# A change to a kernel

A Trainium2 kernel in raw Bass. Each change is traced through the code before it is run; then its result is given, and at the end why.

## The inputs

From the reference program:

~~~python
D_MODEL = 1024
BATCH = 1
SEQ = 512
DEPTH = 2
RMS_EPS = 1e-6
NEG_INF = -1e30
Q_BLOCK = 128
GLA_HEADS = 4
GLA_DK = 64
GLA_DV = 128
GLA_GATE_RANK = 16
GLA_TAU = 16.0
GLA_CHUNK = 64
DSA_HEADS = 4
DSA_HEAD_DIM = 64
IDX_HEADS = 8
IDX_DIM = 32
DSA_TOPK = 256
MLA_HEADS = 4
MLA_Q_RANK = 192
MLA_KV_RANK = 128
MLA_NOPE_DIM = 64
MLA_ROPE_DIM = 32
MLA_V_DIM = 64
MLA_QK_DIM = MLA_NOPE_DIM + MLA_ROPE_DIM
ROPE_THETA = 10000.0
D_FF = 4 * D_MODEL
GLA_WIDTH = GLA_HEADS * GLA_DV
DSA_WIDTH = DSA_HEADS * DSA_HEAD_DIM
MLA_WIDTH = MLA_HEADS * MLA_V_DIM
D_MIX = GLA_WIDTH + DSA_WIDTH + MLA_WIDTH
IN_SPLITS = (
    GLA_HEADS * GLA_DK,
    GLA_HEADS * GLA_DK,
    GLA_WIDTH,
    GLA_WIDTH,
    GLA_GATE_RANK,
    DSA_WIDTH,
    DSA_WIDTH,
    DSA_WIDTH,
    IDX_HEADS * IDX_DIM,
    IDX_DIM,
    IDX_HEADS,
    MLA_Q_RANK,
    MLA_KV_RANK,
    MLA_ROPE_DIM,
)
D_IN = sum(IN_SPLITS)
kernel_name = "hybrid_gla_dsa_mla_parallel_heads"
def setup_inputs(seed: int = 0) -> dict:
    key = jax.random.key(seed)
    ks = jax.random.split(key, 24)
    f32 = jnp.float32
    def dense(k, shape, fan_in, scale=1.0):
        return jax.random.normal(k, shape, f32) * (scale * fan_in ** -0.5)
    def gain(k, shape):
        return 1.0 + 0.02 * jax.random.normal(k, shape, f32)
    res_scale = (2 * DEPTH) ** -0.5
    return {
        "x": jax.random.normal(ks[0], (BATCH, SEQ, D_MODEL), f32),
        "attn_norm": gain(ks[1], (DEPTH, D_MODEL)),
        "w_in": dense(ks[2], (DEPTH, D_MODEL, D_IN), D_MODEL),
        "gla_gate_up": dense(ks[3], (DEPTH, GLA_GATE_RANK, GLA_HEADS * GLA_DK), GLA_GATE_RANK),
        "gla_gate_bias": 0.1 * jax.random.normal(ks[4], (DEPTH, GLA_HEADS * GLA_DK), f32),
        "gla_out_norm": gain(ks[5], (DEPTH, GLA_HEADS, GLA_DV)),
        "dsa_q_norm": gain(ks[6], (DEPTH, DSA_HEAD_DIM)),
        "dsa_k_norm": gain(ks[7], (DEPTH, DSA_HEAD_DIM)),
        "dsa_out_norm": gain(ks[8], (DEPTH, DSA_HEADS, DSA_HEAD_DIM)),
        "mla_q_latent_norm": gain(ks[9], (DEPTH, MLA_Q_RANK)),
        "mla_kv_latent_norm": gain(ks[10], (DEPTH, MLA_KV_RANK)),
        "mla_w_uq": dense(ks[11], (DEPTH, MLA_Q_RANK, MLA_HEADS * MLA_QK_DIM), MLA_Q_RANK),
        "mla_w_ukv": dense(ks[12], (DEPTH, MLA_KV_RANK, MLA_HEADS * (MLA_NOPE_DIM + MLA_V_DIM)), MLA_KV_RANK),
        "mla_q_norm": gain(ks[13], (DEPTH, MLA_QK_DIM)),
        "mla_k_norm": gain(ks[14], (DEPTH, MLA_QK_DIM)),
        "mla_out_norm": gain(ks[15], (DEPTH, MLA_HEADS, MLA_V_DIM)),
        "w_out": dense(ks[16], (DEPTH, D_MIX, D_MODEL), D_MIX, res_scale),
        "mlp_norm": gain(ks[17], (DEPTH, D_MODEL)),
        "w_up": dense(ks[18], (DEPTH, D_MODEL, D_FF), D_MODEL),
        "w_down": dense(ks[19], (DEPTH, D_FF, D_MODEL), D_FF, res_scale),
    }
def setup_inputs(seed=0):
    import zlib
    import numpy as np
    out = dict(_drawn_inputs(seed))
    spreads = {}
    factors = {'gla_gate_bias': 3.843,
     'gla_out_norm': 6.698,
     'dsa_q_norm': 6.673,
     'dsa_k_norm': 6.726,
     'dsa_out_norm': 6.32,
     'mla_q_latent_norm': 7.266,
     'mla_kv_latent_norm': 4.711,
     'mla_q_norm': 6.879,
     'mla_k_norm': 7.346,
     'mla_out_norm': 5.911,
     'mlp_norm': 3.119}
    for name, (base, spread) in spreads.items():
        noise = np.random.default_rng([zlib.crc32(name.encode()), seed]).standard_normal(out[name].shape)
        drawn = base * np.exp(spread * noise) if base else spread * noise
        out[name] = __import__('jax').numpy.asarray(drawn.astype(out[name].dtype))
    for name, factor in factors.items():
        out[name] = (out[name] * factor).astype(out[name].dtype)
    return out
~~~

## The kernel

This version passes the check below. Parts that the changes do not touch are left out, as marked.

~~~python
from contextlib import ExitStack
import numpy as np
import concourse.bass as bass
from concourse import mybir
F32 = mybir.dt.float32
F32R = mybir.dt.float32r
ALU = mybir.AluOpType
ACT = mybir.ActivationFunctionType
P = 128
T = 512
D = 1024
KB = D // P
TB = T // P
# ... lines 14 to 18 left out
GLA_H, GLA_DK, GLA_DV, RANK, TAU, CHUNK = 4, 64, 128, 16, 16.0, 64
H, DH = 4, 64
IDX_H, IDX_D = 8, 32
MIXED = [0, 1, 2, 3, 6, 7, 4, 5]
TOPK = min(256, T // 4)
SEL_AT = {1: 0, 2: 2 * P, 3: 5 * P, 4: 9 * P}
Q_RANK, KV_RANK, NOPE, ROPE = 192, 128, 64, 32
QK = NOPE + ROPE
NCHUNK = T // CHUNK
# ... lines 28 to 30 left out
UNITS = ["iq0", "iq1", "small", "dv", "dv", "dv", "cq", "ckv", "dq0", "dq1", "dk0", "dk1",
         "gq0", "gq1", "gk0", "gk1", "gg0", "gg1", "gg2", "gg3", "gv", "gv", "gv", "gv"]
N_IN = len(UNITS)
# ... lines 34 to 48 left out
C_BLK = C_ID + P
# ... lines 50 to 61 left out
    def at(self, layer, k):
        return self.sem, layer * self.per + (self.start + k + 1)
N_ATT = 2 * H * TB
LEAD, LAG, PLANES = 3, 2, 4
PAIR = 2 * TB
# ... lines 67 to 69 left out
TURNING = ["gs0"] + [f"lg{j}" for j in range(LEAD)]
for _j in range(N_ATT):
    TURNING += [f"lg{_j + LEAD}"] if _j + LEAD < N_ATT else []
    TURNING += [f"gs{SCORE_SLOT[_j]}"] if _j in SCORE_SLOT else []
    TURNING += [f"gst{STAT_SLOT[_j]}"] if _j in STAT_SLOT else []
USES = (
    [("iq0", 0), ("xstat", 6), ("iq1", 1), ("rcol", 7), ("small", 0),
     ("dv0", 4), ("dv1", 5), ("dv2", 6), ("dv3", 7), ("cq", 1), ("glr", 6)]
    + [(f"rel{i}", 2 + i % 2) for i in range(3 * IDX_H)]
    + [("ckv", 0), ("gz0", 4), ("gz1", 5), ("dq0", 1), ("cqst", 6), ("ckvst", 7)]
    + [("dq1", 0), ("dqst0", 2), ("mq0", 4), ("dk0", 1), ("mqst0", 6), ("mrot0", 7)]
    + [("dqst1", 3), ("mq1", 5), ("dk1", 0), ("mqst1", 6), ("mrot1", 7), ("dkst0", 2), ("mq2", 4)]
    + [("gq0", 1), ("mqst2", 6), ("mrot2", 7), ("dkst1", 3), ("mq3", 5)]
    + [("gq1", 0), ("mqst3", 6), ("mrot3", 7), ("krot", 2), ("mk0", 4)]
    + [("gk0", 1), ("mkst0", 6), ("mk1", 5), ("gk1", 0), ("mkst1", 7), ("mk2", 4)]
    + [("gg0", 1), ("mkst2", 6), ("mk3", 5), ("gg1", 0), ("mkst3", 7), ("mv0", 4)]
    + [("gg2", 1), ("mv1", 5), ("ketr0", 2), ("ketr1", 3), ("gg3", 0)]
    + [("gv0", 4), ("gv1", 5), ("gv2", 6), ("gv3", 7)]
    + [("inc00", 4), ("inc01", 5), ("inc10", 6), ("inc11", 7)]
    + [(name, (2, 3, 6)[i % 3]) for i, name in enumerate(TURNING)]
    + [(f"go{h}", 7 * (h % 2)) for h in range(GLA_H)]
    + [(f"pt{j}", 4 + j % 2) for j in range(N_ATT)]
    + [(f"ao{b}", 1 - b % 2) for b in range(2 * H // 2)]
    + [(f"aost{b}", 7) for b in range(2 * H // 2)]
    + [(f"out{d}", 4 + d % 2) for d in range(KB)] + [("mstat", 6)]
)
NO_FILL = ("ao0", "ao1", "ao2", "ao3")
class Banks:
    def __init__(self, ctx, nc):
        self.place, self.per, self.fills = {}, [0] * 8, [0] * 8
# ... lines 100 to 108 left out
    def filled(self, l, name):
        b, _, k = self.place[name]
        return self.fill[b], l * self.fills[b] + (k + 1)
    def vacant(self, l, name):
        b, k, _ = self.place[name]
        return self.free[b], l * self.per[b] + (k + 1)
    def freed(self, l, name):
        b, k, _ = self.place[name]
        return self.free[b], l * self.per[b] + (k + 2)
    def on_fill(self, name):
        return self.fill[self.place[name][0]], 1
    def on_read(self, name):
        return self.free[self.place[name][0]], 1
# ... lines 122 to 127 left out
def build_trunk(nc, x_in, stream, params, consts, out):
    with ExitStack() as ctx:
# ... lines 130 to 143 left out
        xgh, xh0 = place("xgh", [P, KB, T], F32R)
        xgl, xl0 = place("xgl", [P, KB, T], F32R)
        raw, _ = place("raw", [P, 2, 1024])
        wh, _ = place("wh", [P, 2, 1024], F32R)
        wl, _ = place("wl", [P, 2, 1024], F32R)
        gqp, g0 = place("gqp", [P, GLA_H, T])
        kinv, _ = place("kinv", [P, 2, T])
        ke, ke0 = place("ke", [P, 2, TB, 256])
        gvt, _ = place("gvt", [P, TB, GLA_H * GLA_DV])
        e1, _ = place("e1", [P, 2, T])
# ... lines 154 to 166 left out
        st, _ = place("st", [P, NCHUNK, 2, GLA_DV], at=a0)
# ... lines 168 to 187 left out
        rcol, _ = place("rcol", [P, TB])
# ... lines 189 to 196 left out
        blk = con[:, C_BLK:C_BLK + P]
# ... lines 198 to 207 left out
        B = Banks(ctx, nc)
# ... lines 209 to 226 left out
        zeroed = S("zeroed", 6)
# ... lines 228 to 247 left out
        mix_ready = S("mix_ready", KB)
# ... lines 249 to 285 left out
        def _(pool):
# ... lines 287 to 301 left out
            with pool.Fori(0, DEPTH) as l:
                pool.wait_ge(*x_ready.at(l, -1))
                alone(pool)
                pool.memset(ikp[:], 0.0).then_inc(zeroed.sem, 1)
                pool.memset(dqp[:], 0.0).then_inc(zeroed.sem, 1)
                pool.memset(gqp[:], 0.0).then_inc(zeroed.sem, 1)
                pool.wait_ge(*lo_ready.at(l, POOL_LOW[0] + AHEAD - 1))
                for u in POOL_LOW:
# ... lines 310 to 312 left out
                    if u == 7:
                        pool.wait_ge(*B.filled(l, "rel23"))
                        alone(pool)
                        pool.memset(sct[:], 0.0).then_inc(zeroed.sem, 1)
                    if u == 19:
                        pool.wait_ge(*B.filled(l, "mv1"))
                        alone(pool)
                    if u in (19, 21):
                        pool.memset(ke[:, (u - 19) // 2], 0.0).then_inc(zeroed.sem, 1)
# ... lines 322 to 325 left out
                def add_share(g, d):
                    pool.wait_ge(dn_freed[d % 2].sem, l * 16 + g * 4 + (d // 2 + 2))
                    pool.tensor_tensor(x[:, d], x[:, d], rsb[:, d % 2], ALU.add).then_inc(x_ready.sem, 1)
# ... lines 329 to 337 left out
        def _(pe):
            def weights_ready(l, u):
                pe.wait_ge(*lo_ready.at(l, u))
            def n_block(k):
                return slice(k * P, (k + 1) * P)
            def feature_unit(l, u, name, act_h, act_l, order=range(KB), before=None):
                s = u % 2
                weights_ready(l, u)
                pe.wait_ge(*B.vacant(l, name))
                bank = B[name]
                order = list(order)
                for n, k in enumerate(order):
                    if before is not None:
                        before(k)
                    wk_h, wk_l = wh[:, s, n_block(k)], wl[:, s, n_block(k)]
                    last = n == len(order) - 1
                    pe.matmul(bank[:], wk_l, act_h[:, k], start=(n == 0), stop=False)
                    pe.matmul(bank[:], wk_h, act_h[:, k], start=False, stop=False)
                    m = pe.matmul(bank[:], wk_h, act_l[:, k], start=False, stop=last)
                m.then_inc(*B.on_fill(name))
            def token_units(l, u0, blocks, width, stem):
                for i, (ka, kb) in enumerate(blocks):
# ... lines 360 to 362 left out
                    for tb in range(TB):
                        bank = B[f"{stem}{tb}"]
                        if i == 0:
                            pe.wait_ge(*B.vacant(l, f"{stem}{tb}"))
                        for k in range(ka, kb):
# ... lines 368 to 371 left out
                            last = k == KB - 1
# ... lines 373 to 375 left out
                        if i == len(blocks) - 1 and tb < TB - 1:
                            m.then_inc(*B.on_fill(f"{stem}{tb}"))
                    if i == len(blocks) - 1:
                        m.then_inc(*B.on_fill(f"{stem}{TB - 1}"))
                    else:
                        m.then_inc(token_spent.sem, 1)
            def stat(l, name, lhsT, rhs, rows=P):
                pe.wait_ge(*nsq_ready.at(l, norm_index(name)))
                pe.wait_ge(*B.vacant(l, name))
                pe.matmul(B[name][0:rows, :], lhsT, rhs, start=True, stop=True).then_inc(*B.on_fill(name))
            def sq_of(name):
                return sqb[:, norm_index(name) % 2]
            pe.wait_ge(*ones_ready.at(0, 0))
            with pe.Fori(0, DEPTH) as l:
# ... lines 390 to 393 left out
                def total(name, half):
                    pe.wait_ge(*sq_summed.at(l, half * KB + KB - 1))
                    pe.wait_ge(*B.vacant(l, name))
                    pe.matmul(B[name][:], ones[:], lnb[:], start=True, stop=True).then_inc(*B.on_fill(name))
                def mla_q(h):
                    name = f"mq{h}"
                    pe.wait_ge(*nrs_used.at(l, 0))
                    pe.wait_ge(*B.vacant(l, name))
# ... lines 402 to 404 left out
                    pe.matmul(B[name][0:QK], par[0:64, c:c + QK], cqn[0:64, 1], start=False, stop=True)\
                        .then_inc(*B.on_fill(name))
                def mla_q_rest(h):
                    stat(l, f"mqst{h}", ones[0:QK, 0:QK], sq_of(f"mqst{h}")[0:QK], QK)
                    pe.wait_ge(*qg_ready.at(l, h))
                    pe.wait_ge(*B.vacant(l, f"mrot{h}"))
                    alone(pe)
                    pe.matmul(B[f"mrot{h}"][64:QK], con[64:QK, C_ROT:C_ROT + ROPE], tf[64:QK, h % 2],
                              start=True, stop=True).then_inc(*B.on_fill(f"mrot{h}"))
                def mla_k(h):
                    name = f"mk{h}"
                    pe.wait_ge(*nrs_used.at(l, 1))
                    pe.wait_ge(*B.vacant(l, name))
                    c = W_UKV + h * (NOPE + DH)
                    pe.matmul(B[name][0:NOPE], par[:, c:c + NOPE], ckvn[:], start=True, stop=True)\
                        .then_inc(*B.on_fill(name))
                def mla_k_stat(h):
# ... lines 422 to 424 left out
                    pe.wait_ge(*B.vacant(l, name))
                    pe.matmul(B[name][0:QK], ones[0:NOPE, 0:QK], sq_of(name)[0:NOPE], start=True, stop=False)
                    pe.matmul(B[name][0:QK], ones[64:QK, 0:QK], cqn[64:QK, 1], start=False, stop=True)\
                        .then_inc(*B.on_fill(name))
                def mla_v(i):
                    name = f"mv{i}"
                    pe.wait_ge(*B.vacant(l, name))
# ... lines 432 to 436 left out
                    m.then_inc(*B.on_fill(name))
# ... lines 438 to 445 left out
                pe.wait_ge(*B.vacant(l, "rcol"))
                for tb in range(TB):
                    m = pe.transpose(B["rcol"][:, tb * P:(tb + 1) * P], rb[:, tb * P:(tb + 1) * P], ident)
                m.then_inc(*B.on_fill("rcol"))
# ... lines 450 to 454 left out
                pe.wait_ge(*B.vacant(l, "glr"))
# ... lines 456 to 458 left out
                m.then_inc(*B.on_fill("glr"))
                pe.wait_ge(*B.freed(l, "iq1"))
                pe.wait_ge(*ik_ready.at(l, 3))
                for i, (qb, h) in enumerate(REL):
                    pe.wait_ge(*B.vacant(l, f"rel{i}"))
                    n = (qb + 1) * P
                    pe.matmul(B[f"rel{i}"][:, 0:n], iqT[:, h // 4, qb * P:(qb + 1) * P], ikp[:, h % 4, 0:n],
                              start=True, stop=True).then_inc(*B.on_fill(f"rel{i}"))
                unit(7)
                pe.wait_ge(*B.freed(l, "glr"))
                for pr in range(2):
                    pe.wait_ge(*B.vacant(l, f"gz{pr}"))
                    pe.matmul(B[f"gz{pr}"][:], par[0:RANK, W_GATE + pr * P:W_GATE + (pr + 1) * P], glrs[:],
                              start=True, stop=True).then_inc(*B.on_fill(f"gz{pr}"))
                unit(8)
                pe.wait_ge(*nsq_ready.at(l, 0))
                pe.wait_ge(*B.vacant(l, "cqst"))
                pe.matmul(B["cqst"][:], ones[:], sqb[:, 0], start=True, stop=False)
                pe.matmul(B["cqst"][:], ones[0:64, :], lnb[0:64], start=False, stop=True)\
                    .then_inc(*B.on_fill("cqst"))
# ... lines 479 to 497 left out
                pe.wait_ge(*B.vacant(l, "krot"))
                alone(pe)
                pe.matmul(B["krot"][64:QK], con[64:QK, C_ROT:C_ROT + ROPE], kT[64:QK, 2],
                          start=True, stop=True).then_inc(*B.on_fill("krot"))
# ... lines 502 to 514 left out
                unit(18)
                mla_v(1)
                for pr in range(2):
                    pe.wait_ge(*kend_ready.at(l, pr))
                    pe.wait_ge(*B.vacant(l, f"ketr{pr}"))
                    for tb in range(TB):
                        m = pe.transpose(B[f"ketr{pr}"][:, tb * P:(tb + 1) * P],
                                         tf[:, pr, tb * P:(tb + 1) * P], ident)
# ... lines 523 to 542 stand in the diff
                    pe.wait_ge(*B.vacant(l, f"gs{h}"))
                    for tb in range(TB):
                        tk = slice(tb * P, (tb + 1) * P)
                        m = pe.matmul(B[f"gs{h}"][:, tk], kinv[:, h // 2, tk], gqp[:, h, tk], start=True, stop=True)
                    m.then_inc(*B.on_fill(f"gs{h}"))
                def gla_out(h):
                    name = f"go{h}"
                    pe.wait_ge(*B.vacant(l, name))
# ... lines 551 to 553 left out
                    for tb in range(TB):
                        pe.matmul(B[name][:, tb * P:(tb + 1) * P], gvt[:, tb, h * GLA_DV:(h + 1) * GLA_DV],
                                  sct[:, h % 2, tb], start=True, stop=False)
                        for c in (2 * tb, 2 * tb + 1):
                            if c == 0:
                                continue
                            m = pe.matmul(B[name][:, c * CHUNK:(c + 1) * CHUNK], st[:, c, h // 2],
                                          gqp[:, h, c * CHUNK:(c + 1) * CHUNK], start=False,
                                          stop=(c % 2 == 1))
                    m.then_inc(*B.on_fill(name))
                def logits(j):
                    i = j % (H * TB)
                    h, qb = divmod(i, TB)
                    name = f"lg{j}"
                    n = (qb + 1) * P
                    pe.wait_ge(*B.vacant(l, name))
                    if j < H * TB:
# ... lines 571 to 573 left out
                    pe.matmul(B[name][:, 0:n], lhs, rhs, start=True, stop=True).then_inc(*B.on_fill(name))
                def turn(j):
                    name = f"pt{j}"
                    pe.wait_ge(*B.vacant(l, name))
                    pe.wait_ge(*pn_ready.at(l, j))
                    for kb in range(j % TB + 1):
                        m = pe.transpose(B[name][:, kb * P:(kb + 1) * P],
                                         probs(j)[:, kb * P:(kb + 1) * P], ident)
                    m.then_inc(*B.on_fill(name))
                def weigh(j):
                    h, qb = divmod(j % (H * TB), TB)
                    name = f"ao{j // PAIR}"
                    hp = h % 2
                    if j % PAIR == 0:
                        pe.wait_ge(*B.vacant(l, name))
                    pe.wait_ge(*B.freed(l, f"pt{j}"))
                    v = vm if j < H * TB else dvt
                    for kb in range(qb + 1):
                        m = pe.matmul(B[name][hp * 64:(hp + 1) * 64, qb * P:(qb + 1) * P],
                                      v[:, kb, h * DH:(h + 1) * DH], probs_t(j)[:, kb * P:(kb + 1) * P],
                                      start=(kb == 0), stop=(kb == qb))
# ... lines 595 to 603 stand in the diff
                    if j in SCORE_SLOT:
                        gla_scores(SCORE_SLOT[j])
                    if j < N_ATT:
                        turn(j)
                    if j in OUT_SLOT:
                        gla_out(OUT_SLOT[j])
                    if j >= LAG:
                        weigh(j - LAG)
# ... lines 612 to 627 stand in the diff
                    for k in range(KB):
                        if before is not None:
                            before(k)
                        pe.matmul(B.t[s][:], wl[:, s, n_block(k)], src_h[:, k], start=(k == 0), stop=False)
                        pe.matmul(B.t[s][:], wh[:, s, n_block(k)], src_h[:, k], start=False, stop=False)
                        m = pe.matmul(B.t[s][:], wh[:, s, n_block(k)], src_l[:, k], start=False, stop=(k == KB - 1))
                    m.then_inc(filled.sem, 1)
                def up_group(g, before=None):
                    with pe.Fori(0, 4) as p:
                        for s in range(2):
                            mlp_unit(s, [(lo_ready.sem, l * N_UNIT + g * 16 + p * 2 + (N_IN + N_OUT + s + 3)),
                                         (up_freed[s].sem, l * 16 + g * 4 + p + 1),
                                         (dn_freed[s].sem, l * 16 + g * 4 + 1)],
                                     xmh, xml, up_filled[s], before if s == 0 else None)
                def down_group(g):
# ... lines 643 to 647 left out
                    with pe.Fori(0, 4) as p:
                        for s in range(2):
                            mlp_unit(s, [(lo_ready.sem, l * N_UNIT + g * 16 + p * 2 + (N_IN + N_OUT + 8 + s + 3)),
# ... lines 651 to 667 left out
        def _(act):
# ... lines 669 to 672 left out
            def split(s, loads):
                act.wait_ge(raw_loaded[s], 16 * loads)
                act.activation(wh[:, s], raw[:, s], ACT.Copy).then_inc(hi_ready.sem, 1)
            act.preload_act_table_set("natural_log_exp_and_others")
            def gained(l, half, k, dst, g):
                act.activation(dst[:, k], x[:, k], ACT.Copy, scale=gain(g + k)).then_inc(xh_ready.sem, 1)
                if k >= 2:
                    act.wait_ge(*sq_summed.at(l, half * KB + k - 2))
# ... lines 681 to 688 left out
            with act.Fori(0, DEPTH) as l:
                links = [0]
                def link(ins):
                    links[0] += 1
                    ins.then_inc(act_chain.sem, 1)
                    act.wait_ge(*act_chain.at(l, links[0] - 1))
# ... lines 695 to 701 left out
                def query_square(h):
                    square(f"mqst{h}", B[f"mq{h}"][0:QK, :], slice(0, QK), wait=B.filled(l, f"mq{h}"))
# ... lines 704 to 707 left out
                    act.activation(tf[0:QK, h % 2], B[f"mq{h}"][0:QK, :], ACT.Copy, scale=gain(G_MQ, 0, QK))\
                        .then_inc(*B.on_read(f"mq{h}"))
                def factor(name, n, rows=P):
                    i = norm_index(name)
                    act.wait_ge(*B.filled(l, name))
                    act.wait_ge(*nrs_ready.at(l, i - 1))
                    act.activation(lnb[0:rows], B[name][0:rows, :], ACT.Ln, scale=1.0 / n, bias=eps[0:rows])\
                        .then_inc(*B.on_read(name))
# ... lines 716 to 718 left out
                def tasks(u):
                    if u == 0:
                        act.wait_ge(*B.filled(l, "xstat"))
                        act.activation(rb[:], B["xstat"][:], ACT.Ln, scale=1.0 / D, bias=eps)\
                            .then_inc(*B.on_read("xstat"))
# ... lines 724 to 732 left out
                    if u == 6:
                        act.wait_ge(*B.filled(l, "glr"))
                        act.activation(glrs[:], B["glr"][0:RANK, :], ACT.Copy).then_inc(*B.on_read("glr"))
                        for i, (qb, h) in enumerate(REL):
                            n = (qb + 1) * P
                            act.wait_ge(*B.filled(l, f"rel{i}"))
                            if i >= 2:
                                act.wait_ge(*rel_used.at(l, i - 2))
                            act.activation(sqb[:, i % 2, 0:n], B[f"rel{i}"][:, 0:n], ACT.Relu)\
                                .then_inc(*B.on_read(f"rel{i}"))
                    if u == 7:
                        for pr in range(2):
                            act.wait_ge(*B.filled(l, f"gz{pr}"))
                            bias = gain(G_BIAS + pr)
                            act.activation(tf[:, pr], B[f"gz{pr}"][:], ACT.Identity, bias=bias)
                            act.activation(e2[:, pr], B[f"gz{pr}"][:], ACT.Abs, bias=bias)\
                                .then_inc(*B.on_read(f"gz{pr}"))
# ... lines 750 to 785 left out
                    if u == 13:
                        factor("mqst3", QK, QK)
                        square("mkst0", B["mk0"][0:NOPE, :], slice(0, NOPE), wait=B.filled(l, "mk0"))
                    if 14 <= u <= 17:
                        if u < 17:
                            h = u - 13
                            square(f"mkst{h}", B[f"mk{h}"][0:NOPE, :], slice(0, NOPE), wait=B.filled(l, f"mk{h}"))
                        factor(f"mkst{u - 14}", QK, QK)
                    if u in (17, 18):
                        i = u - 17
                        act.wait_ge(*B.filled(l, f"mv{i}"))
                        act.activation(vm[:, 2 * i:2 * i + 2], B[f"mv{i}"][:].rearrange("p (t c) -> p t c", t=2), ACT.Copy)\
                            .then_inc(*B.on_read(f"mv{i}"))
# ... lines 799 to 808 left out
                    if u == 5:
                        for tb in range(2):
                            act.wait_ge(*B.filled(l, f"dv{tb}"))
                            act.wait_ge(*B.freed(l, "rcol"))
                            act.activation(dvt[:, tb], B[f"dv{tb}"][:, 0:DVW], ACT.Copy, scale=rcol[:, tb:tb + 1])\
                                .then_inc(*B.on_read(f"dv{tb}"))
                    if u == 22:
                        act.wait_ge(*zeroed.at(l, 5))
                        for pr in range(2):
                            act.wait_ge(*B.filled(l, f"ketr{pr}"))
# ... lines 819 to 821 left out
                            act.activation(ke[64:P, 1, :, cols], src[64:P], ACT.Copy).then_inc(*B.on_read(f"ketr{pr}"))
                    if u == 23:
                        for tb in range(2):
                            act.wait_ge(*B.filled(l, f"gv{tb}"))
                            act.activation(gvt[:, tb], B[f"gv{tb}"][:], ACT.Copy, scale=rcol[:, tb:tb + 1])\
                                .then_inc(*B.on_read(f"gv{tb}"))
# ... lines 828 to 830 left out
                def mix_high(j, k):
                    act.wait_ge(*mixf_ready.at(l, j))
                    act.activation(xgh[:, k], tf[:, j % 2], ACT.Copy).then_inc(mixh_ready.sem, 1)
                def exponentials(j):
                    n = (j % TB + 1) * P
# ... lines 836 to 838 left out
                def turned(j):
                    n = (j % TB + 1) * P
                    act.wait_ge(*B.filled(l, f"pt{j}"))
                    if j >= PLANES:
                        act.wait_ge(*weighed.at(l, j - PLANES))
                    act.activation(probs_t(j, n), B[f"pt{j}"][:, 0:n], ACT.Copy)\
                        .then_inc(*B.on_read(f"pt{j}"))
                def out_square(b):
                    square(f"aost{b}", B[f"ao{b}"][:], wait=weighed.at(l, PAIR * (b + 1) - 1))
                def out_mix(b):
                    factor(f"aost{b}", DH)
                    mix_high(4 + b, MIXED[4 + b])
                for j in range(LEAD - 1):
                    exponentials(j)
                for j in range(N_ATT):
                    if j + LEAD - 1 < N_ATT:
                        exponentials(j + LEAD - 1)
                    turned(j)
                    if j - 1 in OUT_SLOT:
                        h = OUT_SLOT[j - 1]
                        square(f"gst{h}", B[f"go{h}"][:], wait=B.filled(l, f"go{h}"))
                    if j in STAT_SLOT:
                        factor(f"gst{STAT_SLOT[j]}", GLA_DV)
                    if j - 1 in STAT_SLOT:
# ... lines 863 to 869 stand in the diff
                for d in range(KB):
                    next_unit(N_IN + d)
                    act.wait_ge(*B.freed(l, f"out{d}"))
                    gained(l, 1, d, xmh, G_MLP)
                def hidden_group(g):
                    with act.Fori(0, 4) as p:
                        for s in range(2):
                            act.wait_ge(up_filled[s].sem, l * 16 + g * 4 + p + 1)
# ... lines 878 to 890 left out
                for d in range(KB):
# ... lines 892 to 895 left out
                    gained(l + 1, 0, d, xgh, G_ATTN)
        @block.vector
        def _(vec):
# ... lines 899 to 902 left out
            def low_part(s, hi_wait):
                vec.wait_ge(*hi_wait)
                vec.tensor_tensor(wl[:, s], raw[:, s], wh[:, s], ALU.subtract).then_inc(lo_ready.sem, 1)
# ... lines 906 to 908 left out
            def gained_low(l, half, k, dst_h, dst_l, g):
                vec.wait_ge(*xh_ready.at(l, half * KB + k))
                vec.scalar_tensor_tensor(dst_l[:, k], x[:, k], gain(g + k), dst_h[:, k],
                                         ALU.mult, ALU.subtract).then_inc(xl_ready.sem, 1)
# ... lines 913 to 918 left out
            with vec.Fori(0, DEPTH) as l:
                links = [0]
                def link(ins):
                    links[0] += 1
                    ins.then_inc(vec_chain.sem, 1)
                    vec.wait_ge(*vec_chain.at(l, links[0] - 1))
# ... lines 925 to 927 left out
                def evacuate(name, dst, rows=slice(0, P), factor=None):
                    vec.wait_ge(*B.filled(l, name))
                    f = rb[rows] if factor is None else factor
                    vec.tensor_tensor(dst, B[name][rows, :], f, ALU.mult).then_inc(*B.on_read(name))
# ... lines 932 to 953 left out
                def dsa_queries(pr):
                    f = use_factor(f"dqst{pr}")
                    if pr == 0:
                        vec.wait_ge(*zeroed.at(l, 1))
                    for hp in range(2):
                        r = slice(64 * hp, 64 * hp + 64)
                        op = vec.scalar_tensor_tensor(dqp[r, 2 * pr + hp], dqr[r, pr], gain(G_DQ, r.start, r.stop),
                                                      f[r], ALU.mult, ALU.mult)
                    op.then_inc(nrs_used.sem, 1)
                def dsa_keys(pr):
                    f = use_factor(f"dkst{pr}")
                    vec.scalar_tensor_tensor(dkn[:, pr], dkn[:, pr], gain(G_DK), f, ALU.mult, ALU.mult)\
                        .then_inc(nrs_used.sem, 1)
                def mla_gain(h):
                    vec.wait_ge(*B.freed(l, f"mq{h}"))
                    vec.tensor_tensor(qT[64:QK, h], tf[64:QK, h % 2], cos, ALU.mult).then_inc(qg_ready.sem, 1)
                def mla_queries(h):
                    vec.wait_ge(*B.filled(l, f"mrot{h}"))
                    vec.wait_ge(*qg_ready.at(l, h))
                    after(vec.tensor_tensor(tf[64:QK, h % 2], B[f"mrot{h}"][64:QK, :], sin, ALU.mult),
                          B.on_read(f"mrot{h}")[0], B.freed(l, f"mrot{h}")[1])
                    link(vec.tensor_tensor(tf[64:QK, h % 2], tf[64:QK, h % 2], qT[64:QK, h], ALU.add))
                    f = use_factor(f"mqst{h}")
                    after(vec.tensor_tensor(qT[0:QK, h], tf[0:QK, h % 2], f[0:QK], ALU.mult),
                          nrs_used.sem, nrs_used.at(l, norm_index(f"mqst{h}"))[1])
                def mla_keys(h):
                    f = use_factor(f"mkst{h}")
                    vec.scalar_tensor_tensor(kT[0:NOPE, h], B[f"mk{h}"][0:NOPE, :], gain(G_MK, 0, NOPE), f[0:NOPE],
                                             ALU.mult, ALU.mult).then_inc(*B.on_read(f"mk{h}"))
                    vec.tensor_tensor(kT[64:QK, h], kT[64:QK, 3], f[64:QK], ALU.mult).then_inc(nrs_used.sem, 1)
                def silu(h):
                    vec.wait_ge(*gexp_ready.at(l, h))
                    link(vec.reciprocal(pb[:, h % 2], pb[:, h % 2]))
                    vec.tensor_tensor(gg[:, h], gg[:, h], pb[:, h % 2], ALU.mult).then_inc(gg_ready.sem, 1)
                def tasks(u):
                    if u == 0:
# ... lines 990 to 995 stand in the diff
                        vec.wait_ge(*zeroed.at(l, 0))
                        vec.tensor_tensor(ikp[64:96, 2], B["small"][64:96, :], rb[64:96], ALU.mult)\
                            .then_inc(ik_ready.sem, 1)
                        vec.tensor_tensor(kT[64:QK, 0], B["small"][96:P, :], rb[96:P], ALU.mult)\
                            .then_inc(*B.on_read("small"))
                        vec.wait_ge(*B.freed(l, "small"))
                        vec.tensor_scalar(kT[64:QK, 2], kT[64:QK, 0], gain(G_MK, 64, QK), None, ALU.mult)\
# ... lines 1003 to 1013 stand in the diff
                            vec.tensor_scalar(dvt[:, tb], B[f"dv{tb}"][:, 0:DVW], rcol[:, tb:tb + 1], None, ALU.mult)\
                                .then_inc(*B.on_read(f"dv{tb}"))
                        vec.wait_ge(*B.freed(l, "dv1"))
                        vec.wait_ge(*B.freed(l, "dv2"))
                        vec.wait_ge(*B.freed(l, "dv3"))
                        link(vec.tensor_scalar(iws[:], dvt[:, 1:4, H * DH:H * DH + IDX_H],
                                               float(IDX_H * IDX_D) ** -0.5, None, ALU.mult))
                    if u == 6:
                        evacuate("cq", cqn[:, 0])
                        for i, (qb, h) in enumerate(REL):
# ... lines 1024 to 1026 left out
                            after(vec.scalar_tensor_tensor(dst, sqb[:, i % 2, 0:n], iws[:, qb - 1, h:h + 1],
                                                           causal(qb) if h == 0 else dst, ALU.mult, ALU.add),
                                  rel_used.sem, rel_used.at(l, i)[1])
                    if u == 7:
                        evacuate("ckv", ckvn[:])
                        for pr in range(2):
                            vec.wait_ge(*gate_ready.at(l, pr))
                            link(vec.scalar_tensor_tensor(e1[:, pr], tf[:, pr], 0.0, e2[:, pr],
                                                          ALU.min, ALU.subtract))
                            vec.tensor_tensor_scan(tf[:, pr], con[:, C_SCAN:C_SCAN + T], e1[:, pr], 0.0,
                                                   ALU.mult, ALU.add).then_inc(decay_ready.sem, 1)
                    if u in (8, 9):
                        evacuate(f"dq{u - 8}", dqr[:, u - 8])
                    if u == 8:
                        f = use_factor("cqst")
                        vec.scalar_tensor_tensor(cqn[:, 0], cqn[:, 0], gain(G_QLAT), f, ALU.mult, ALU.mult)
                        vec.scalar_tensor_tensor(cqn[0:64, 1], cqn[0:64, 1], gain(G_QLAT + 1, 0, 64), f[0:64],
                                                 ALU.mult, ALU.mult).then_inc(nrs_used.sem, 1)
# ... lines 1045 to 1060 left out
                    if u in (12, 13):
                        pr = u - 12
                        vec.wait_ge(*exp_ready.at(l, pr))
                        vec.wait_ge(*zeroed.at(l, 2))
                        link(vec.scalar_tensor_tensor(kinv[:, pr], rb[:], GLA_DK ** -0.5, e1[:, pr],
                                                      ALU.mult, ALU.mult))
                        vec.wait_ge(*B.filled(l, f"gq{pr}"))
                        vec.tensor_tensor(gqp[0:64, 2 * pr], B[f"gq{pr}"][0:64, :], kinv[0:64, pr], ALU.mult)
                        vec.tensor_tensor(gqp[64:P, 2 * pr + 1], B[f"gq{pr}"][64:P, :], kinv[64:P, pr], ALU.mult)\
                            .then_inc(*B.on_read(f"gq{pr}"))
# ... lines 1071 to 1074 left out
                    if u == 13:
                        mla_queries(3)
                        vec.wait_ge(*B.filled(l, "krot"))
# ... lines 1078 to 1081 left out
                    if u in (14, 15):
                        pr = u - 14
                        link(vec.tensor_tensor(e2[:, pr], e2[:, pr], rb[:], ALU.mult))
                        vec.wait_ge(*B.filled(l, f"gk{pr}"))
                        vec.tensor_tensor(kinv[:, pr], B[f"gk{pr}"][:], e2[:, pr], ALU.mult)\
                            .then_inc(*B.on_read(f"gk{pr}"))
                        vec.wait_ge(*B.freed(l, f"gk{pr}"))
                        dec = e1[:, pr].rearrange("p (c t) -> p c t", t=CHUNK)[:, :, CHUNK - 1:CHUNK]
                        vec.tensor_tensor(tf[:, pr].rearrange("p (c t) -> p c t", t=CHUNK),
                                          kinv[:, pr].rearrange("p (c t) -> p c t", t=CHUNK),
                                          dec.to_broadcast([P, NCHUNK, CHUNK]), ALU.mult)\
# ... lines 1093 to 1099 left out
                    if u == 23:
                        for tb in range(2, TB):
                            vec.wait_ge(*B.filled(l, f"gv{tb}"))
                            vec.tensor_scalar(gvt[:, tb], B[f"gv{tb}"][:], rcol[:, tb:tb + 1], None, ALU.mult)\
                                .then_inc(*B.on_read(f"gv{tb}"))
# ... lines 1105 to 1107 left out
                done = 0
                for u in range(N_IN):
                    if u not in POOL_LOW:
                        low_part(u % 2, hi_ready.at(l, u + AHEAD))
                    tasks(u)
                    select_steps(done, per_slot.get(u, 0))
                    done += per_slot.get(u, 0)
                assert done == steps
# ... lines 1116 to 1140 stand in the diff
                        vec.wait_ge(*B.filled(l, f"go{h - 2}"))
                    src = B[f"gs{h}"][:].rearrange("p (t c) -> p t c", t=TB)
                    for hp in range(2):
                        r = slice(64 * hp, 64 * hp + 64)
                        m = con[r, C_GM:C_GM + CHUNK].unsqueeze(1).to_broadcast([64, TB, CHUNK])
                        op = vec.tensor_tensor(sct[r, h % 2, :, r], src[r, :, r], m, ALU.mult)
                    op.then_inc(*B.on_read(f"gs{h}"))
                def mix(j, name, bank, g, gate=None):
                    f = use_factor(name)
                    op = vec.scalar_tensor_tensor(tf[:, j % 2], B[bank][:], gain(g), f, ALU.mult, ALU.mult)
                    op.then_inc(*B.on_read(bank))
# ... lines 1152 to 1154 left out
                    else:
                        vec.tensor_tensor(tf[:, j % 2], tf[:, j % 2], gg[:, gate], ALU.mult)\
                            .then_inc(mixf_ready.sem, 1)
                    vec.sem_inc(nrs_used.sem, 1)
                def mix_low(j):
                    vec.wait_ge(*mixh_ready.at(l, j))
                    vec.tensor_tensor(xgl[:, MIXED[j]], tf[:, j % 2], xgh[:, MIXED[j]], ALU.subtract)\
                        .then_inc(mix_ready.sem, 1)
                def mask_max(j):
                    qb = j % TB
                    n = (qb + 1) * P
                    scale = (QK if j < H * TB else DH) ** -0.5
                    mask = scores_of(qb) if j >= H * TB and qb >= 1 else causal(qb)
                    vec.wait_ge(*B.filled(l, f"lg{j}"))
                    if j >= PLANES:
                        vec.wait_ge(*B.filled(l, f"pt{j - PLANES}"))
                    alone(vec)
                    vec.tensor_tensor_reduce(probs(j, n), B[f"lg{j}"][:, 0:n], mask, -scale, 3.4e38,
                                             ALU.add, ALU.min, nb[:, j:j + 1]).then_inc(*B.on_read(f"lg{j}"))
                def normalise(j):
                    n = (j % TB + 1) * P
                    vec.wait_ge(*p_ready.at(l, j))
                    link(vec.reciprocal(rinv[:, j:j + 1], rsum[:, j:j + 1]))
                    vec.tensor_scalar(probs(j, n), probs(j, n), rinv[:, j:j + 1], None, ALU.mult)\
# ... lines 1179 to 1187 stand in the diff
                        normalise(j + 1)
                    if j + LEAD < N_ATT:
                        mask_max(j + LEAD)
                    if j - 1 in SCORE_SLOT:
                        masked_scores(SCORE_SLOT[j - 1])
                    if j - 1 in STAT_SLOT:
                        h = STAT_SLOT[j - 1]
# ... lines 1195 to 1203 stand in the diff
                vec.wait_ge(*lo_ready.at(l, N_IN + AHEAD - 1))
                for d in range(KB):
                    low_part(d % 2, hi_ready.at(l, N_IN + d + AHEAD))
                    vec.wait_ge(*B.filled(l, f"out{d}"))
                    vec.tensor_tensor(x[:, d], x[:, d], B[f"out{d}"][:], ALU.add).then_inc(*B.on_read(f"out{d}"))
                    gained_low(l, 1, d, xmh, xml, G_MLP)
                def hidden_group(g):
                    with vec.Fori(0, 4) as p:
                        for s in range(2):
                            vec.wait_ge(hh_ready.sem, l * 32 + g * 8 + p * 2 + (s + 1))
                            vec.tensor_tensor(sqb[:, s], tf[:, s], tf[:, s], ALU.mult).then_inc(hid_ready.sem, 1)
# ... lines 1215 to 1217 left out
                            low_part(s, (hi_ready.sem, l * N_UNIT + g * 16 + p * 2 + (N_IN + N_OUT + AHEAD + 1 + s)))
                def share(g, p, s):
                    vec.wait_ge(dn_filled[s].sem, l * 16 + g * 4 + p + 1)
                    vec.wait_ge(x_ready.sem, l * 32 + g * 8 + p * 2 + (7 + s))
                    vec.tensor_tensor(rsb[:, s], B.t[s][:], rb[:], ALU.mult).then_inc(dn_freed[s].sem, 1)
                    low_part(s, (hi_ready.sem, l * N_UNIT + g * 16 + p * 2 + (N_IN + N_OUT + 8 + AHEAD + 1 + s)))
# ... lines 1224 to 1226 left out
                vec.wait_ge(*B.filled(l, "mstat"))
                vec.tensor_scalar(rb[:], B["mstat"][:], 1.0 / D, EPS, ALU.mult, ALU.add).then_inc(*B.on_read("mstat"))
# ... lines 1229 to 1308 left out
def constant_block():
# ... lines 1310 to 1320 left out
    half = ROPE // 2
# ... lines 1322 to 1344 left out
~~~

## The check

Each version is built for the chip and then run in the instruction-level simulator with its race detector on. The run must end, and the outputs must be finite and agree with the reference within bounds. A version can fail by a data race, a semaphore race, a deadlock, NaN or inf, wrong values, a read of memory that it has not written, or a refusal by the build. The simulator fills memory that was never written with NaN and refuses most reads of bytes that still belong to an earlier tile.

## Change 1, to the kernel above

~~~diff
--- before.py
+++ after.py
@@ -523,20 +523,6 @@
                     m.then_inc(*B.on_fill(f"ketr{pr}"))
                 unit(19)
                 token_units(l, 20, [(0, 2), (2, 4), (4, 6), (6, 8)], GLA_H * GLA_DV, "gv")
-                for tb in range(TB):
-                    pe.wait_ge(*B.freed(l, f"gv{tb}"))
-                pe.wait_ge(*B.freed(l, "ketr1"))
-                for pr in range(2):
-                    for half in range(2):
-                        name = f"inc{pr}{half}"
-                        pe.wait_ge(*B.vacant(l, name))
-                        for c in range(4 * half, min(4 * half + 4, NCHUNK - 1)):
-                            for hp in range(2):
-                                h = 2 * pr + hp
-                                m = pe.matmul(B[name][hp * 64:(hp + 1) * 64, (c % 4) * P:(c % 4 + 1) * P],
-                                              ke[:, c % 2, c // 2, h * GLA_DK:(h + 1) * GLA_DK],
-                                              gvt[:, c // 2, h * GLA_DV:(h + 1) * GLA_DV], start=True, stop=True)
-                        m.then_inc(*B.on_fill(name))
                 pe.wait_ge(*B.freed(l, "gq1"))
                 pe.wait_ge(*B.freed(l, "gk1"))
                 def gla_scores(h):
@@ -595,9 +581,38 @@
                     m.then_inc(weighed.sem, 1)
                 pe.wait_ge(*nrs_used.at(l, norm_index("mkst3")))
                 pe.wait_ge(*B.freed(l, "mv1"))
+                FIRST_OUT = {N_ATT - 1: (0, 2), N_ATT: (2, 4), N_ATT + 1: (4, KB - 1)}
+                def first_out(n0, n1):
+                    s = N_IN % 2
+                    if n0 == 0:
+                        weights_ready(l, N_IN)
+                        pe.wait_ge(*B.vacant(l, "out0"))
+                    for n in range(n0, n1):
+                        k = MIXED[n]
+                        pe.wait_ge(*mix_ready.at(l, n))
+                        wk_h, wk_l = wh[:, s, n_block(k)], wl[:, s, n_block(k)]
+                        pe.matmul(B["out0"][:], wk_l, xgh[:, k], start=(n == 0), stop=False)
+                        pe.matmul(B["out0"][:], wk_h, xgh[:, k], start=False, stop=False)
+                        m = pe.matmul(B["out0"][:], wk_h, xgl[:, k], start=False, stop=(n == KB - 1))
+                    if n1 == KB:
+                        m.then_inc(*B.on_fill("out0"))
                 gla_scores(0)
                 for j in range(LEAD):
                     logits(j)
+                for tb in range(TB):
+                    pe.wait_ge(*B.freed(l, f"gv{tb}"))
+                pe.wait_ge(*B.freed(l, "ketr1"))
+                for pr in range(2):
+                    for half in range(2):
+                        name = f"inc{pr}{half}"
+                        pe.wait_ge(*B.vacant(l, name))
+                        for c in range(4 * half, min(4 * half + 4, NCHUNK - 1)):
+                            for hp in range(2):
+                                h = 2 * pr + hp
+                                m = pe.matmul(B[name][hp * 64:(hp + 1) * 64, (c % 4) * P:(c % 4 + 1) * P],
+                                              ke[:, c % 2, c // 2, h * GLA_DK:(h + 1) * GLA_DK],
+                                              gvt[:, c // 2, h * GLA_DV:(h + 1) * GLA_DV], start=True, stop=True)
+                        m.then_inc(*B.on_fill(name))
                 for j in range(N_ATT + LAG):
                     if j + LEAD < N_ATT:
                         logits(j + LEAD)
@@ -612,16 +627,15 @@
                     if j in STAT_SLOT:
                         h = STAT_SLOT[j]
                         stat(l, f"gst{h}", ones[:], sq_of(f"gst{h}"))
-                    if j % PAIR == LAG + 1 and j > PAIR:
+                    if j % PAIR == LAG + 2 and j > PAIR:
                         b = j // PAIR - 1
                         stat(l, f"aost{b}", blk, sq_of(f"aost{b}"))
-                def mix_part(k):
-                    if k == MIXED[1]:
-                        stat(l, "aost3", blk, sq_of("aost3"))
-                    pe.wait_ge(*mix_ready.at(l, MIXED.index(k)))
-                for d in range(KB):
-                    feature_unit(l, N_IN + d, f"out{d}", xgh, xgl, order=MIXED,
-                                 before=mix_part if d == 0 else None)
+                    if j in FIRST_OUT:
+                        first_out(*FIRST_OUT[j])
+                stat(l, "aost3", blk, sq_of("aost3"))
+                first_out(KB - 1, KB)
+                for d in range(1, KB):
+                    feature_unit(l, N_IN + d, f"out{d}", xgh, xgl, order=MIXED)
                 def mlp_unit(s, waits, src_h, src_l, filled, before=None):
                     for w in waits:
                         pe.wait_ge(*w)
@@ -863,7 +877,7 @@
                         mix_high(STAT_SLOT[j - 1], STAT_SLOT[j - 1])
                     if j % PAIR == LAG and j > PAIR:
                         out_square(j // PAIR - 1)
-                    if j % PAIR == LAG + 2 and j > PAIR:
+                    if j % PAIR == LAG + 3 and j > PAIR:
                         out_mix(j // PAIR - 1)
                 out_square(3)
                 out_mix(3)
@@ -990,6 +1004,11 @@
                         evacuate("iq0", iqT[:, 0])
                     if u == 1:
                         evacuate("iq1", iqT[:, 1])
+                        vec.wait_ge(*B.filled(l, "rcol"))
+                        vec.tensor_copy(rcol[:].unsqueeze(2),
+                                        B["rcol"][:].rearrange("p (t c) -> p t c", t=TB)[:, :, 0:1])\
+                            .then_inc(*B.on_read("rcol"))
+                        vec.wait_ge(*B.freed(l, "rcol"))
                     if u == 2:
                         vec.wait_ge(*B.filled(l, "small"))
                         link(vec.tensor_tensor(cqn[0:64, 1], B["small"][0:64, :], rb[0:64], ALU.mult))
@@ -1003,11 +1022,6 @@
                             .then_inc(kr_ready.sem, 1)
                         vec.wait_ge(*kr_ready.at(l, 0))
                         vec.tensor_tensor(kT[64:QK, 3], kT[64:QK, 2], cos, ALU.mult).then_inc(krg_ready.sem, 1)
-                        vec.wait_ge(*B.filled(l, "rcol"))
-                        vec.tensor_copy(rcol[:].unsqueeze(2),
-                                        B["rcol"][:].rearrange("p (t c) -> p t c", t=TB)[:, :, 0:1])\
-                            .then_inc(*B.on_read("rcol"))
-                        vec.wait_ge(*B.freed(l, "rcol"))
                     if u == 5:
                         for tb in range(2, TB):
                             vec.wait_ge(*B.filled(l, f"dv{tb}"))
@@ -1116,25 +1130,6 @@
                 for qb in (3, 2, 1):
                     vec.wait_ge(*taken[qb])
                     link(vec.tensor_scalar(scores_of(qb), scores_of(qb), TAKEN * 0.5, NEG, ALU.is_gt, ALU.mult))
-                vec.wait_ge(*zeroed.at(l, 3))
-                for pr in range(2):
-                    for c in range(NCHUNK - 1):
-                        name = f"inc{pr}{c // 4}"
-                        inc = B[name][:, (c % 4) * P:(c % 4 + 1) * P]
-                        if c % 4 == 0:
-                            vec.wait_ge(*B.filled(l, name))
-                        last = c % 4 == 3 or c == NCHUNK - 2
-                        if c == 0:
-                            op = vec.tensor_copy(st[:, 1, pr], inc)
-                        else:
-                            op = vec.scalar_tensor_tensor(st[:, c + 1, pr], st[:, c, pr],
-                                                          e1[:, pr, c * CHUNK + CHUNK - 1:c * CHUNK + CHUNK], inc,
-                                                          ALU.mult, ALU.add)
-                        if last:
-                            op.then_inc(*B.on_read(name))
-                            vec.wait_ge(*B.freed(l, name))
-                        else:
-                            link(op)
                 def masked_scores(h):
                     vec.wait_ge(*B.filled(l, f"gs{h}"))
                     if h >= 2:
@@ -1179,9 +1174,28 @@
                         .then_inc(pn_ready.sem, 1)
                 def out_mix(b):
                     mix(4 + b, f"aost{b}", f"ao{b}", (G_MLA if b < 2 else G_DSA) + b % 2)
+                vec.wait_ge(*zeroed.at(l, 3))
                 masked_scores(0)
                 for j in range(LEAD):
                     mask_max(j)
+                for pr in range(2):
+                    for c in range(NCHUNK - 1):
+                        name = f"inc{pr}{c // 4}"
+                        inc = B[name][:, (c % 4) * P:(c % 4 + 1) * P]
+                        if c % 4 == 0:
+                            vec.wait_ge(*B.filled(l, name))
+                        last = c % 4 == 3 or c == NCHUNK - 2
+                        if c == 0:
+                            op = vec.tensor_copy(st[:, 1, pr], inc)
+                        else:
+                            op = vec.scalar_tensor_tensor(st[:, c + 1, pr], st[:, c, pr],
+                                                          e1[:, pr, c * CHUNK + CHUNK - 1:c * CHUNK + CHUNK], inc,
+                                                          ALU.mult, ALU.add)
+                        if last:
+                            op.then_inc(*B.on_read(name))
+                            vec.wait_ge(*B.freed(l, name))
+                        else:
+                            link(op)
                 normalise(0)
                 for j in range(N_ATT):
                     if j + 1 < N_ATT:
@@ -1195,9 +1209,9 @@
                         mix(h, f"gst{h}", f"go{h}", G_GLA + h, gate=h)
                     if j - 2 in STAT_SLOT:
                         mix_low(STAT_SLOT[j - 2])
-                    if j % PAIR == LAG + 2 and j > PAIR:
+                    if j % PAIR == LAG + 3 and j > PAIR:
                         out_mix(j // PAIR - 1)
-                    if j % PAIR == LAG + 3 and j > PAIR:
+                    if j % PAIR == LAG + 4 and j > PAIR:
                         mix_low(4 + j // PAIR - 1)
                 out_mix(3)
                 mix_low(7)
~~~

### Trace

1. The hunks, in order.
- PE a: the four `inc{pr}{half}` groups (banks 4, 5, 6, 7), with their `freed` waits on `gv0..3` and `ketr1`, leave their place after `token_units(... "gv")`.
- PE b: `FIRST_OUT` and `first_out` are added (bank of `out0`, weight slot `N_IN % 2`, `mix_ready`). The `inc` groups are put after `gla_scores(0)` and `logits(0..2)`.
- PE c: the `aost` stat moves from remainder 3 to 4. `first_out` calls enter the loop, `stat aost3` and `first_out(7, 8)` follow it, and the output loop starts at d = 1.
- ACT: `out_mix` moves from remainder 4 to 5.
- DVE a and b: the `rcol` copy moves from a later place in `tasks` to u == 1 (bank 7).
- DVE c and e: the `st` scan over the `inc` banks moves after `masked_scores(0)` and three `mask_max` calls. The `zeroed.at(l, 3)` wait stays ahead of `masked_scores(0)`.
- DVE f: `out_mix` goes to remainder 5, `mix_low` to remainder 6.
- `USES` and `TURNING` are not in the diff.

2. Bank order around hunk PE a/b. `USES` has `[("inc00", 4), ("inc01", 5), ("inc10", 6), ("inc11", 7)]` and only then `(name, (2, 3, 6)[i % 3])` over `TURNING`. `TURNING` starts `gs0, lg0, lg1, lg2`, so i = 0 gives gs0 bank 2, i = 1 lg0 bank 3, i = 2 lg1 bank 6, i = 3 lg2 bank 2. Thus lg1 and inc10 share bank 6, with inc10 listed first.

3. Numbers for bank 6 in the order of `USES`: xstat 0, dv2 1, glr 2, cqst 3, mqst0 4, mqst1 5, mqst2 6, mqst3 7, mkst0 8, mkst2 9, gv2 10, inc10 11, lg1 12. The constructor body is left out, so the numbering is tested by the printed methods. `vacant` waits for k + 1 and `freed` for k + 2, so `freed` of one use equals `vacant` of the next only if k counts uses in the bank in list order. The previous order on PE (gv, inc, gs0, lg0, lg1) matches that list.

4. The new PE stream for l = 0 is: the gv units, `freed gq1`, `freed gk1`, the later waits on `mkst3` and `mv1`, `gla_scores(0)`, `logits(0)`, `logits(1)`, `logits(2)`, then the inc groups. Does gs0 get through? Its bank 2 was last used by ketr0, which ACT frees in its u == 22 task with no need of inc. Yes. Does lg0 get through? Its bank 3 was last used by ketr1, also freed at u == 22. Yes.

5. Does lg1 get through? `logits(1)` does `pe.wait_ge(*B.vacant(l, name))`, which is free[6] >= 13. With everything through gv2 read, the count equals `freed(gv2)` = 12. The thirteenth is the read of inc10. That read is on DVE: `op.then_inc(*B.on_read(name))` at the last step of half 0 of pr = 1, behind `vec.wait_ge(*B.filled(l, name))` for inc10. The fill is `m.then_inc(*B.on_fill(name))` on PE, now placed after `logits(2)`. PE therefore waits for something that only its own later instructions make possible.

6. Can anything else supply the thirteenth increment? `on_read` of a bank 6 name is issued once for each use. The uses after inc10 in bank 6 are lg1 and later `TURNING` names, then `mstat`. The read of lg1 is in `mask_max(1)`, behind `vec.wait_ge(*B.filled(l, "lg1"))`, which needs the lg1 matmul itself. No other printed line increments free[6]. An initial grant larger than one would let each `vacant` pass before the preceding read and would break `freed` for every name, for instance the DVE wait `B.freed(l, name)` right after the scan. The wait cannot be met.

7. DVE from its own side: `masked_scores(0)` passes with gs0, `mask_max(0)` passes with lg0, and `mask_max(1)` waits on the fill of lg1. The scan is after it. Even if PE had filled inc10, DVE would not reach the scan before lg1. So both engines have lg1 ahead of inc10, against the bank list. ACT calls `exponentials(0)` and `exponentials(1)` before its loop; the body is partly left out, and the calls print no read of inc10. The hardware does not reorder a matmul past this: the Trainium skill, TensorE page, says matmuls start and complete in program order and only LDWEIGHTS is pulled ahead.

8. The `rcol` move. At u == 1 DVE waits for the fill of `rcol` after evacuating iq1. PE makes the rcol transposes from `rb`, and `USES` lists rcol after iq1 and before small, so the fill does not depend on the later evacuation of small as far as the list shows. The PE lines just before the transposes are left out. The bank 7 order (rcol, then dv3) is unchanged, and the DVE wait on `freed(rcol)` moves with the copy. The first DVE use of the column at u == 5 still comes later. No fault is printed here.

9. The `aost` shift. ACT `out_square` stays at remainder 2: j = 10, 18, 26. PE stat is at j = 12, 20, 28, and both `out_mix` calls at 13, 21, 29. DVE `mix_low` is at 14, 22, 30. The next user of ao0's bank 1 is ao2, whose first `weigh(16)` is at PE j = 18, with ao0 freed at DVE j = 13. This is later than before but in time.

10. `first_out`. out0 is bank 4, whose preceding use is pt30, turned at PE j = 30 and read by ACT `turned(30)`. The call at j = 31 comes after `turn(31)` in bank 5, so `vacant(out0)` can be met. Units n = 0..1 at j = 31, 2..3 at j = 32, 4..6 at j = 33, and n = 7 after `aost3`. The n = 6 wait needs `mix_low(6)`, which DVE issues at j = 30. The start flag is only on n = 0 and no other matmul goes to bank 4 between, so the accumulation would hold. These parts look sound.

11. `zeroed.at(l, 3)` is the sct memset after ikp, dqp and gqp, and it still precedes the first sct write. The moved `link` calls keep trace order on DVE, so `vec_chain` counts follow the issue order.

12. Weighing: the only fault found is met first and on every schedule, in layer 0. PE stops at `vacant(lg1)` with free[6] at 12 against 13, DVE stops on the fill of lg1, and the others run out of work behind them. Nothing wrong can be written to an output before that stop. The forecast is a deadlock.

Verdict before the run: it deadlocks (chance of passing: 2 in 100).

### Result

The version deadlocked.

~~~text
DeadlockException: Deadlock detected!
simulate(): machine quiescent with 11 timeline(s) still parked — deadlock:
  Core 0: PE waits for ACT, ACT waits for DVE, DVE waits for PE.
  The program has branches, so an instruction said to be still to come may never run.
  Core 0: PE is stuck at I-1588 (Matmult, kernel.py:560): bank6_freed (Sem114) is 12 and must be >= 13. ACT I-2939 (Activation, kernel.py:736) adds 1 on each pass of its loop, and ACT is stuck in that loop at I-3615; 25 more instructions would add to it.
  Core 0: ACT is stuck at I-3615 (Activation, kernel.py:851): bank6_freed (Sem114) is 12 and must be >= 14. DVE I-4547 (TensorScalarPtr, kernel.py:1028) adds 1 on each pass of its loop, and DVE is stuck in that loop at I-5531; 25 more instructions would add to it.
  Core 0: DVE is stuck at I-5531 (EventSemaphore, just before kernel.py:1167): bank6_filled (Sem106) is 11 and must be >= 13. PE I-503 (Matmult, kernel.py:397) adds 1 on each pass of its loop, and PE is stuck in that loop at I-1588; 25 more instructions would add to it.
  Core 0: SP is stuck at I-6644 (FusedRegOps, just before kernel.py:280): lo_ready (Sem131) is 28 and must be >= 29. PL I-196 (TensorTensor, kernel.py:311) adds 1 on each pass of its loop, and PL is stuck in that loop at I-28
~~~

## Trying a fix

Steps 5 to 7 found this. The message has PE at `bank6_freed` 12 against 13, `vacant(lg1)`, and DVE at `bank6_filled` 11 against 13, `filled(lg1)`. `USES` must list inc10 after lg1 and before the next bank 6 name of `TURNING`, matching both moved streams.

~~~diff
--- before.py
+++ after.py
@@ -86,6 +86,7 @@
     + [("gg2", 1), ("mv1", 5), ("ketr0", 2), ("ketr1", 3), ("gg3", 0)]
     + [("gv0", 4), ("gv1", 5), ("gv2", 6), ("gv3", 7)]
+    + [(name, (2, 3, 6)[i % 3]) for i, name in enumerate(TURNING)][:LEAD + 1]
     + [("inc00", 4), ("inc01", 5), ("inc10", 6), ("inc11", 7)]
-    + [(name, (2, 3, 6)[i % 3]) for i, name in enumerate(TURNING)]
+    + [(name, (2, 3, 6)[i % 3]) for i, name in enumerate(TURNING)][LEAD + 1:]
     + [(f"go{h}", 7 * (h % 2)) for h in range(GLA_H)]
     + [(f"pt{j}", 4 + j % 2) for j in range(N_ATT)]
~~~

Bank 6 now runs gv2, lg1, inc10, so `vacant(lg1)` is 12, `vacant(inc10)` is 13, met by `mask_max(1)`, which precedes the scan. The slices leave every bank assignment and the other banks' orders alone. The remaining risk is storage reuse: the first three `mask_max` calls now write probabilities before the `inc` matmuls read `ke` and `gvt`, and the placements are left out. A pass is likelier than not. Chance of passing: 80 in 100.

The patched version passed the check.

The run confirms that the slices of `TURNING` in `USES` end the deadlock and that the storage reuse the forecast feared does no harm in the simulator; the patched version was not run on a chip. It cures the fault by giving bank 6 the order in which the moved lines issue. No hunk is given up, though none was tested alone. Issuing the `inc` groups on PE before `logits(1)` and the scan on DVE before `mask_max(1)` would by the same count free `lg1` too, though it was not run and takes back part of those moves; moving the PE groups alone would not, because `mask_max(1)` would still stand ahead of the scan.

## Why change 1 failed

The rule comes from the code's `vacant` and `freed`: the order of `USES` within a bank has to equal the order in which that bank's uses are issued, since each target counts the reads of all uses listed earlier. Before the change the inc groups and their scan came before `gs0` and the logits, in list order; after it `lg1` was issued and read ahead of `inc10`, which `USES` still listed first. A chip would hang too: the Trainium skill's page on debugging hangs lists unsatisfiable semaphore waits as a cause.

The trace in hindsight. Steps 5 to 7 decided it, and they hold. Step 1 mislabels two hunks: the diff has five DVE hunks, so what it calls e and f are the fourth and the fifth. Step 3 rested on the left-out constructor and step 8 on left-out PE lines before the rcol transposes. The result bears out the numbering for bank 6. The patched version keeps the `rcol` move, the `aost` shift and `first_out`, so the judgements of steps 8 to 11 agree with a pass in the simulator, where the check ran them together.

To carry over. When a change moves matmul groups or their readers in a kernel whose semaphore targets come from a fixed list of bank uses, compare the new issue order in each bank with that list, and work out the first `vacant` wait of every use that overtook another.
